# A change to a kernel

A Trainium2 kernel in raw Bass. Each change is traced through the code before it is run; then its result is given, and at the end why.

## The inputs

From the reference program:

~~~python
D_MODEL = 1024
BATCH = 1
SEQ = 512
DEPTH = 2
N_MIXERS = 2
N_A_LAYERS = (DEPTH + 1) // 2
N_B_LAYERS = DEPTH // 2
EPS = 1e-6
HG_HEADS = 6
HG_KDIM = 128
HG_VDIM = 128
HG_CHUNK = 64
HG_F = HG_HEADS * HG_KDIM
HG_V = HG_HEADS * HG_VDIM
MLA_HEADS = 6
MLA_Q_LORA = 384
MLA_KV_LORA = 256
MLA_NOPE = 128
MLA_ROPE = 64
MLA_QK = MLA_NOPE + MLA_ROPE
MLA_VDIM = 128
ROPE_THETA = 10000.0
Q_BLOCK = 128
MEM_LEN = 256
MEM_HEADS = 4
MEM_HDIM = 64
MEM_W = MEM_HEADS * MEM_HDIM
MIX_W = 768
OUT_W = MIX_W + MEM_W
HG_IN_W = 2 * HG_F + 2 * HG_V + MEM_W
MLA_IN_W = MLA_Q_LORA + MLA_KV_LORA + MLA_ROPE + MEM_W
D_FF = 2816
CONV_W = 3
DEPTH_2 = 1
CTX_LEN = 256
GRID_W = 64
W_CONV = 512
W_FNO = 512
N_FGROUPS = 4
N_HEADS = 8
HEAD_DIM = 64
W_ATTN = N_HEADS * HEAD_DIM
WIN_H = 8
WIN_W = 16
Q_BLOCK_W = 16
K_BLOCK_W = 2 * WIN_W
N_BRANCH = 3
NEG_INF = -1e30
D_IN = 4 * W_CONV + 2 * W_FNO + 4 * W_ATTN + N_BRANCH * D_MODEL
KV_LO = 4 * W_CONV + 2 * W_FNO + W_ATTN
def setup_inputs(seed=0):
    out = dict(first_inputs(seed))
    for name, value in second_inputs(seed + 1).items():
        if name != "x":
            out[name + "_2"] = value
    return out
def setup_inputs(seed=0):
    import zlib
    import numpy as np
    out = dict(_drawn_inputs(seed))
    spreads = {}
    factors = {'mix_norm_g': 3.416,
     'ffn_norm_g': 2.847,
     'mem_norm_g': 8.0,
     'mem_q_norm_g': 8.0,
     'mem_k_norm_g': 8.0,
     'conv_b': 2.941,
     'hg_lb_logits': 2.729,
     'hg_out_norm_g': 4.768,
     'mla_qa_norm_g': 8.0,
     'mla_kva_norm_g': 8.0,
     'mla_q_norm_g': 8.0,
     'mla_k_norm_g': 8.0,
     'ctx_2': 8.0,
     'c_ctx_2': 3.944,
     'norm_g_2': 5.454,
     'b_ada_2': 8.0,
     'b_in_2': 8.0,
     'b_conv_2': 64.0,
     'rpb_2': 200.0,
     'w_br_c_2': 2.769}
    for name, (base, spread) in spreads.items():
        noise = np.random.default_rng([zlib.crc32(name.encode()), seed]).standard_normal(out[name].shape)
        drawn = base * np.exp(spread * noise) if base else spread * noise
        out[name] = __import__('jax').numpy.asarray(drawn.astype(out[name].dtype))
    for name, factor in factors.items():
        out[name] = (out[name] * factor).astype(out[name].dtype)
    return out
~~~

## The kernel

This version passes the check below. Parts that the changes do not touch are left out, as marked.

~~~python
from contextlib import ExitStack
import numpy as np
import concourse.bass as bass
from concourse import mybir
from concourse.alu_op_type import AluOpType as ALU
F32, F32R, U32, I32 = mybir.dt.float32, mybir.dt.float32r, mybir.dt.uint32, mybir.dt.int32
ACT = mybir.ActivationFunctionType
AX = mybir.AxisListType.X
P, T, D, KC = 128, 512, 1024, 8
NMEM = 256
FF = 2816
FC = FF // P
# ... lines 13 to 18 left out
S_M = 0
S_Z0 = S_M + 4
S_O0 = S_Z0 + 13
S_U0 = S_O0 + 4
S_D0 = S_U0 + 22
S_Z1 = S_D0 + 16
S_UQ = S_Z1 + 4
S_UKV = S_UQ + 3
S_O1 = S_UKV + 3
S_U1 = S_O1 + 4
S_D1 = S_U1 + 22
S_QKV = S_D1 + 16
S_GC = S_QKV + 8
# ... lines 32 to 35 left out
S_F = S_BA + 2
S_GF = S_F + 4
S_BF = S_GF + 4
S_O2 = S_BF + 2
# ... lines 40 to 62 left out
class Chain:
    def __init__(self, eng, sem):
        self.eng, self.sem, self.n = eng, sem, 0
    def __call__(self, ins):
        self.n += 1
        ins.then_inc(self.sem, 1)
        self.eng.wait_ge(self.sem, self.n)
def build(nc, dr, out):
    KB = 1024
    base = 16512
    RAW, WHI, WLO, HR, XT, CONST, SCR, WORK = (base + KB * k for k in (0, 16, 32, 48, 80, 96, 106, 118))
    def at(name, off, shape, dt=F32):
# ... lines 75 to 79 left out
    hh = at("hh", HR, [P, KC, T], F32R)
    hl = at("hl", HR + 16 * KB, [P, KC, T], F32R)
# ... lines 82 to 92 left out
    def w(name, kb, shape, dt=F32):
        return at(name, WORK + int(kb * KB), shape, dt)
# ... lines 95 to 126 left out
    wq, wk, wcz, wvr = (w(n, k, [P, 4, T]) for n, k in (("wq", 0), ("wk", 8), ("wcz", 16), ("wvr", 24)))
    vtok = w("vtok", 32, [P, 8, T])
    wkc, wvc, vct = w("wkc", 48, [P, 4, NMEM]), w("wvc", 52, [P, 4, NMEM]), w("vct", 56, [P, 2, T])
    wbias = w("wbias", 60, [P, 8, 8, 48])
    wbm = w("wbm", 72, [P, 4, NMEM])
    pr2 = w("pr2", 76, [P, 3, T])
# ... lines 133 to 139 stand in the diff
    mm_ = w("mm_", 32, [P, KC, T])
    sig = w("sig", 48, [P, KC, T])
    atmp = w("atmp", 16, [P, 2, T])
    az = w("az", 20, [P, 2, T])
    acc2 = w("acc2", 24, [P, 2, T])
# ... lines 145 to 151 left out
    ps = nc.alloc_psum_tensor("ps", [P, 8, T], F32)
    def cc(name, a=0, n=None):
        return con[:, COFF[name] + a:COFF[name] + a + (n or dict(CON)[name])]
# ... lines 155 to 162 left out
    with ExitStack() as ctx:
# ... lines 164 to 166 left out
        hi_ready, lo_ready = sem("hi_ready"), sem("lo_ready")
        used = sem("used")
        emptied = sem("emptied")
        x_in, c_in, m_in = sem("x_in"), sem("c_in"), sem("m_in")
        tr, ev = sem("tr"), sem("ev")
        sq_ready, sq_added, sum_ready, rstd_ready = sem("sq_ready"), sem("sq_added"), sem("sum_ready"), sem("rstd_ready")
        msq_ready, msq_added = sem("msq_ready"), sem("msq_added")
        t_ready, thi_ready, split_done = sem("t_ready"), sem("thi_ready"), sem("split_done")
# ... lines 175 to 187 left out
        q_act, q_dve = sem("q_act"), sem("q_dve")
        ctx_in, b_in, dft_in = sem("ctx_in"), sem("b_in"), sem("dft_in")
        vt_c, vt_tr, vt_ev = sem("vt_c"), sem("vt_tr"), sem("vt_ev")
# ... lines 191 to 194 left out
        Q_MEM = 0
        Q_H0 = Q_MEM + 16
        Q_Y0 = Q_H0 + 8
        Q_F0 = Q_Y0 + 8
        Q_H1 = Q_F0 + 8
        Q_C1 = Q_H1 + 8
        Q_Y1 = Q_C1 + 5
        Q_F1 = Q_Y1 + 8
        Q_H2 = Q_F1 + 8
# ... lines 204 to 206 left out
        Q_BF = Q_BA + 4
        Q_M2 = Q_BF + 4
# ... lines 209 to 222 left out
        def _(sp):
            sp.dma_start(xtok[:], dr["x"].rearrange("a (t p) d -> p (a t) d", p=P)).then_inc(x_in, 16)
            def load(s, src):
                if s >= 2:
                    sp.wait_ge(lo_ready, s - 1)
                wd = src.shape[1]
                sp.dma_start(wraw[:, s % 2, 0:wd], src).then_inc(raw_ready[s % 2], 16)
            def load_many(s0, n, dram):
                wd = dram.shape[2]
                i0 = 0
# ... lines 233 to 235 left out
                with sp.Fori(0, (n - i0) // 2) as i:
                    for u in range(2):
                        s = s0 + i0 + u
                        src = dram[bass.ds(2 * i + (i0 + u), 1), :, :].rearrange("a p n -> (a p) n")
                        sp.wait_ge(lo_ready, 2 * i + (s - 1))
                        sp.dma_start(wraw[:, s % 2, 0:wd], src).then_inc(raw_ready[s % 2], 16)
            load_many(0, S_O0, dr["w0"])
            sp.wait_ge(used, S_O0)
            for a in range(NADA):
                if a >= 4:
                    sp.wait_ge(ada_used, a - 3)
                sp.dma_start(ada[:, a % 4, :], dr["wada"][a]).then_inc(ada_in[a % 4], 16)
# ... lines 248 to 254 left out
        def _(pe):
            mm = nc.tensor.matmul
            def three(o, wsl, asl, K, moving_w=False):
                for k in range(K):
                    for n, (a, b) in enumerate(((0, 0), (0, 1), (1, 0))):
                        l, r = (wsl(a, k), asl(b, k)) if not moving_w else (asl(b, k), wsl(a, k))
                        last = mm(o, l, r, start=(k == 0 and n == 0), stop=(k == K - 1 and n == 2))
                return last
            def wv(par, cols, width=256, off=0, n=P):
# ... lines 264 to 273 stand in the diff
                if m == 0:
                    return
                if m == 1:
                    for u in range(2):
                        s = S + i0 + u
                        pe.wait_ge(emptied, max(s - lead, S))
                        pe.wait_ge(lo_ready, s + 1)
                        body(s % 2).then_inc(used, 1)
                    return
                with pe.Fori(0, m) as i:
                    for u in range(2):
                        s = S + i0 + u
                        pe.wait_ge(emptied, 2 * i + (s - lead))
                        pe.wait_ge(lo_ready, 2 * i + (s + 1))
                        body(s % 2).then_inc(used, 1)
            def plain(par, act=None, K=8):
                a = act or hv_()
                for b in range(2):
                    last = three(ps[:, 2 * par + b, :], wv(par, 256, off=b * P), a, K)
                return last
            pe.wait_ge(c_in, 32)
            pe.wait_ge(m_in, 16)
            for n in range(4):
                if n >= 2:
                    pe.wait_ge(ev, n - 1)
                for j in range(4):
                    k, mt = 2 * n + j // 2, j % 2
                    last = nc.tensor.transpose(ps[:, 4 + n % 2, j * P:(j + 1) * P], mtok[:, mt, k * P:(k + 1) * P], cc("ident"))
                last.then_inc(tr, 1)
            pe.wait_ge(x_in, 16)
            for n in range(8):
                if n == 2:
                    pe.wait_ge(msq_added, 8)
                    mm(ps[:, 6, 0:NMEM], cc("ones"), msq[:, 2, :], start=True, stop=True).then_inc(sum_ready, 1)
                pe.wait_ge(ev, n + 3)
                for tt in range(4):
                    last = nc.tensor.transpose(ps[:, 4 + n % 2, tt * P:(tt + 1) * P], xtok[:, tt, n * P:(n + 1) * P], cc("ident"))
                last.then_inc(tr, 1)
            def norm_sum(n):
                pe.wait_ge(sq_added, 8 * n + 8)
                mm(ps[:, 7, :], cc("ones"), sqacc, start=True, stop=True).then_inc(sum_ready, 1)
            norm_sum(0)
            def mem_proj(l):
# ... lines 317 to 319 left out
                pe.wait_ge(split_done, Q_MEM + 8 * l + 8)
                pe.wait_ge(lo_ready, s + 1)
                for b in range(2):
                    last = three(ps[:, 2 * (s % 2), b * NMEM:(b + 1) * NMEM], wv(s % 2, 256, off=b * P), act, 8)
                last.then_inc(used, 1)
                s += 1
                pe.wait_ge(lo_ready, s + 1)
# ... lines 327 to 329 left out
                last.then_inc(used, 1)
# ... lines 331 to 333 left out
            def hn_sums(r, mats):
                if r >= 2:
                    pe.wait_ge(hn_rstd, r - 1)
                for j, m in enumerate(mats):
                    i = HN_AT[r] + j
                    pe.wait_ge(hn_sq, i + 1)
                    lhs, rhs = m(i)
                    mm(ps[:, 4 + r % 2, :], lhs, rhs, start=(j == 0), stop=(j == len(mats) - 1)).then_inc(hn_mm, 1)
            def whole(name):
# ... lines 343 to 350 stand in the diff
                                 lambda a, k: (hh, hl)[a][:, k, tt * P:(tt + 1) * P], 8, moving_w=True)
                return last
            slot_loop(S_Z0 + 6, 3, tok_major)
            slot_loop(S_Z0 + 9, 4, plain)
# ... lines 355 to 364 left out
            for hf in range(2):
                pe.wait_ge(g_dve, 3)
                if hf == 0:
                    pe.wait_ge(emptied, S_O0)
# ... lines 369 to 393 left out
                    last = nc.tensor.transpose(ps[:, n % 2, c * P:(c + 1) * P], hKL[:, n, c * P:(c + 1) * P], cc("ident"))
# ... lines 395 to 436 left out
                            last = nc.tensor.transpose(ps[:, b, j * P:(j + 1) * P], prs[kind][:, u % 3, j * P:(j + 1) * P], cc("ident"))
# ... lines 438 to 446 left out
            def mem_attention(l, q, kmm, vmm):
# ... lines 448 to 451 left out
                def pv(g, b):
                    for h in (2 * g, 2 * g + 1):
                        for c in range(2):
                            last = mm(ps[64 * (h % 2):64 * (h % 2) + 64, b, :], vmm[:, c, h * 64:(h + 1) * 64],
                                      pts[l][h % 2][:, c, :], start=(c == 0), stop=(c == 1))
                    return last
                prs["mem"] = (pr0, pr1)[l]
                r = (H_QM0, H_QM1)[l]
                attention("mem", (A_M0, A_M1)[l], (G_M0, G_M1)[l], scores, pv, lambda: pe.wait_ge(hn_done, r + 2))
# ... lines 461 to 472 stand in the diff
                    for n in range(2):
                        s = S_D + 2 * n
                        pe.wait_ge(emptied, 4 * i + (s - 2))
                        for hf in range(2):
                            pe.wait_ge(lo_ready, 4 * i + (s + hf + 1))
                            par = (s + hf) % 2
                            for k in range(11):
                                for m, (a, b) in enumerate(((0, 0), (0, 1), (1, 0))):
                                    last = mm(ps[:, n, :], (whi, wlo)[a][:, par, k * P:(k + 1) * P],
                                              (gh, gl)[b][:, 11 * hf + k, :],
                                              start=(hf == 0 and k == 0 and m == 0), stop=(hf == 1 and k == 10 and m == 2))
# ... lines 484 to 491 stand in the diff
            def uq(par):
                for b in range(3):
                    last = three(ps[:, b, :], wv(par, 384, off=b * P), hv_(), 3)
                return last
            slot_loop(S_UQ, 3, uq, lead=0)
            pe.wait_ge(split_done, Q_C1 + 5)
# ... lines 498 to 505 left out
            def half(h, rhs):
                r = slice(64 * (h % 2), 64 * (h % 2) + 64)
                return lambda i: (con[r, COFF["ones"]:COFF["ones"] + P], rhs[r, :])
            for h in range(HH):
                hn_sums(H_Q1 + h, [whole("ones"), half(h, sqr[:, 0, :])])
                if h % 2 == 1:
# ... lines 512 to 514 left out
                    mm(ps[:, 6, :], cc("rot"), mqr[:, h // 2, :], start=True, stop=True).then_inc(rot_mm, 1)
            pe.wait_ge(kq_ready, 1)
            pe.wait_ge(rot_rd, 3)
            mm(ps[:, 6, :], cc("rot"), z1[:, 5, :], start=True, stop=True).then_inc(rot_mm, 1)
# ... lines 519 to 530 left out
            def mla_pv(h, b):
                for i in range(4):
                    t = slice(i * P, (i + 1) * P)
                    for j in range(i + 1):
                        last = mm(ps[:, b, t], mv[:, j, h * P:(h + 1) * P], pt1[h % 2][:, j, t], start=(j == 0), stop=(j == i))
# ... lines 536 to 581 stand in the diff
                q = wq[r, h // 2, cb * P:(cb + 1) * P]
                ks = wk[r, h // 2, :].rearrange("p (r c) -> p r c", c=64)[:, :, KCS[cb]:KCS[cb] + 32]
                mm(ps[:, b, 0:256].rearrange("p (r c) -> p r c", c=32), q, ks, start=True, stop=True)
                return mm(ps[:, b, 256:512], q, wkc[r, h // 2, :], start=True, stop=True)
# ... lines 586 to 594 left out
            def win_ready():
                pe.wait_ge(vt_ev, 12)
                pe.wait_ge(emptied, S_GC)
# ... lines 598 to 600 left out
            def branch(S, q):
                pe.wait_ge(split_done, q + 4)
                for s in (S, S + 1):
                    pe.wait_ge(emptied, max(S, s - 1))
                    pe.wait_ge(lo_ready, s + 1)
                    for b in range(4):
                        last = three(ps[:, 4 * (s % 2) + b, :], wv(s % 2, 512, off=b * P),
                                     lambda a, k: (bh, bl)[a][:, k, :], 4)
                    last.then_inc(used, 1)
# ... lines 610 to 624 left out
            for g in range(4):
# ... lines 626 to 628 left out
                for tt in range(4):
                    for i in range(2):
                        last = mm(ps[:, 6 + g % 2, :], xc[:, tt, g, i * P:(i + 1) * P], dft[:, 4 * i + tt, :],
                                  start=(tt == 0 and i == 0), stop=(tt == 3 and i == 1))
# ... lines 633 to 640 stand in the diff
                tt, q = n // 2, n % 2
                if n >= 2:
                    pe.wait_ge(y_ev, n - 1)
                for i in range(4):
                    k = 4 * q + i
                    last = nc.tensor.transpose(ps[:, n % 2, i * P:(i + 1) * P], yT[:, k, tt * P:(tt + 1) * P], cc("ident"))
                last.then_inc(y_tr, 1)
        @block.gpsimd
        def _(pool):
            def lo(s, i=None):
                n = s + 1 if i is None else 2 * i + (s + 1)
                pool.wait_ge(hi_ready, n)
                nc.gpsimd.tensor_tensor(wlo[:, s % 2, :], wraw[:, s % 2, :], whi[:, s % 2, :].bitcast(F32),
                                        ALU.subtract).then_inc(lo_ready, 1)
# ... lines 655 to 672 left out
            for n in range(32):
                cb, h = n // 8, n % 8
                if n == 0:
                    pool.wait_ge(b_in, 128)
                if n >= 4:
                    pool.wait_ge(mx_ready, A_W + n - 3)
                off = (0, -8, -8, -16)[cb] + 16
# ... lines 680 to 684 left out
        def _(act):
            A = nc.scalar.activation
            link = Chain(act, ch_act)
            state = {"conv": 0, "q": 0, "ada": False}
            act.dma_start(con[:], dr["con"]).then_inc(c_in, 16)
            act.dma_start(vec[:], dr["vec"]).then_inc(c_in, 16)
            act.dma_start(mtok[:], dr["mem"].rearrange("a (t p) d -> p (a t) d", p=P)).then_inc(m_in, 16)
            nc.scalar.preload_act_table_set("natural_log_exp_and_others")
            def conv(s, i=None, step=2):
                k = 0 if i is None else i
                h = step // 2
                if s >= 2 or i is not None:
                    act.wait_ge(used, k * step + (s - 1))
                act.wait_ge(raw_ready[s % 2], k * (16 * h) + 16 * (s // 2 + 1))
                A(whi[:, s % 2, :], wraw[:, s % 2, :], ACT.Copy).then_inc(hi_ready, 1)
            def conv_upto(n):
                while state["conv"] <= min(n, NS - 1):
                    conv(state["conv"])
                    state["conv"] += 1
            def hi(dst, src=None, wd=T):
                q = state["q"]
                act.wait_ge(t_ready, q + 1)
                A(dst, (src if src is not None else tb[q % 2])[:, 0:wd], ACT.Copy).then_inc(thi_ready, 1)
                state["q"] += 1
            def squares(n, wait):
                for k in range(8):
# ... lines 711 to 714 left out
                    A(tb[k % 2], xT[:, k, :], ACT.Square).then_inc(sq_ready, 1)
            def rnorm(i, src, dst, scale, eps):
                act.wait_ge(sum_ready, i + 1)
                link(A(dst, src, ACT.Ln, bias=eps, scale=scale))
                A(dst, dst, ACT.Exp, scale=-0.5).then_inc(rstd_ready, 1)
# ... lines 720 to 722 left out
            for n in range(8):
                act.wait_ge(ev, n // 2 + 1)
                if n >= 2:
                    act.wait_ge(msq_added, n - 1)
# ... lines 727 to 744 left out
            def hn_ln(r, scale, eps):
# ... lines 746 to 749 left out
                A(rstd, rstd, ACT.Exp, scale=-0.5).then_inc(hn_rstd, 1)
# ... lines 751 to 757 left out
            act.wait_ge(emptied, S_Z0 + 3)
            A(cs, vv("cc", 0, 16), ACT.Silu).then_inc(ada_cs, 1)
            A(hq[:], hq[:], ACT.Silu).then_inc(g_act, 1)
            act.wait_ge(emptied, S_Z0 + 13)
            A(hgate[:], hgate[:], ACT.Silu).then_inc(g_act, 1)
            A(hk[:], hk[:], ACT.Sigmoid).then_inc(g_act, 1)
            nc.scalar.preload_act_table_set("natural_log_exp_and_others")
            act.wait_ge(g_dve, 1)
            A(lbx[:, 0:18], lbx[:, 0:18], ACT.Exp).then_inc(g_act, 1)
            act.wait_ge(g_dve, 2)
            A(hE[:], hb[:], ACT.Ln).then_inc(g_act, 1)
            for j in range(14):
                hf = j % 2
                act.wait_ge(lv_d, j + 1)
                A(hE[:, 3 * hf:3 * hf + 3, :], hE[:, 3 * hf:3 * hf + 3, :], ACT.Exp).then_inc(lv_e, 1)
            act.wait_ge(lv_d, 15)
            A(hE[:], hE[:], ACT.Exp).then_inc(lv_e, 1)
            act.wait_ge(st_k, 1)
            A(hE[:], hb[:], ACT.Exp).then_inc(lv_e, 1)
# ... lines 777 to 779 left out
            for n in range(HH):
                act.wait_ge(st_tr, n + 1)
                A(hkT[:, n, :, :], ps[:, n % 2, 0:3 * P].rearrange("p (c k) -> p c k", k=P), ACT.Copy).then_inc(st_tc, 1)
# ... lines 783 to 791 left out
            def attention(kind, U0, G0, prb, evac, pvbuf, chunk=None):
                us = units(kind)
                for n in range(len(us) + 4):
# ... lines 795 to 802 left out
                    if 2 <= n < len(us) + 2:
# ... lines 804 to 806 left out
                        w_ = pvbuf(m)
                        if w_:
                            act.wait_ge(pv_done, w_)
                        dst, src = evac(m, ps[:, (7, 3)[u % 2], :])
                        A(dst, src, ACT.Copy).then_inc(pt_ready, 1)
# ... lines 812 to 820 left out
            def out_proj(S, n):
                conv_upto(S + 1)
                conv_upto(S + 2)
                for j in range(4):
                    conv_upto(S + j + 1)
                    act.wait_ge(emptied, S + j + 1)
                    for k in (2 * j, 2 * j + 1):
                        i = 8 * n + k
                        act.wait_ge(sq_added, i - 1)
                        A(tb[k % 2], xT[:, k, :], ACT.Square).then_inc(sq_ready, 1)
            out_proj(S_O0, 1)
            nc.scalar.preload_act_table_set("natural_log_exp_and_others")
            rnorm(2, ps[:, 7, :], rstd, 1.0 / D, cc("e1"))
            for k in range(8):
                hi(hh[:, k, :])
# ... lines 836 to 848 stand in the diff
                            wc = cw + 88 + 22 * ab + u
                            A(scr[:, 2 * u + ab, :], ps[:, 2 * par + ab, :], ACT.Identity, bias=vec[:, bass.ds(2 * i + col, 1)],
                              scale=vec[:, bass.ds(2 * i + wc, 1)]).then_inc(f_acc, 1)
                        act.wait_ge(f_conv, 2 * i + (b0 + u + 1))
                        A(scr[:, 2 * u, :], scr[:, 2 * u, :], ACT.Silu).then_inc(f_silu, 1)
# ... lines 854 to 860 stand in the diff
                        conv_upto(S + 2 * k + j)
                    act.wait_ge(emptied, S + 2 * k + 2)
                    i = 8 * n + k
                    act.wait_ge(sq_added, i - 1)
                    A(tb[k % 2], xT[:, k, :], ACT.Square).then_inc(sq_ready, 1)
            ffn_up(S_U0, 0)
            ffn_down(S_D0, 2)
            act.wait_ge(used, S_Z1)
            act.dma_start(posi[:], bass.AP(tensor=dr["pos"].tensor, offset=0, ap=[[0, P], [1, T]])).then_inc(pos_in, 16)
# ... lines 870 to 874 left out
            for j, dst in enumerate((sinT, cosT)):
                act.wait_ge(rp_d, j + 1)
                A(dst[:], posf[:, j, :], ACT.Sin).then_inc(rp_a, 1)
# ... lines 878 to 880 left out
            hn_sq_(H_C1, [(lambda j=j: act.wait_ge(emptied, S_Z1 + j // 2 + 1), z1[:, j, :]) for j in range(3)])
            hn_sq_(H_C1 + 1, [(lambda j=j: act.wait_ge(emptied, S_Z1 + 3), z1[:, 3 + j, :]) for j in range(2)])
# ... lines 883 to 891 left out
            act.wait_ge(emptied, S_O1)
            act.wait_ge(split_done, Q_C1 + 5)
            for h in range(HH):
# ... lines 895 to 897 left out
                A(sqr[r, 0, :], mqr[r, h // 2, :], ACT.Square).then_inc(hn_sq, 1)
                hn_ln(H_Q1 + h, 1.0, cc("e192"))
            for h in range(HH):
                hn_sq_(H_K1 + h, [(None, mkn[:, h, :])])
                act.wait_ge(hn_mm, HN_AT[H_K1 + h])
                A(sqr[0:64, 1, :], posf[0:64, 0, :], ACT.Square).then_inc(hn_sq, 1)
# ... lines 904 to 916 left out
            rnorm(4, ps[:, 7, :], rstd, 1.0 / D, cc("e1"))
            for k in range(8):
                hi(hh[:, k, :])
            ffn_up(S_U1, 1)
            ffn_down(S_D1, 4)
            nc.scalar.preload_act_table_set("natural_log_exp_and_others")
            act.wait_ge(used, S_QKV)
            act.dma_start(ctok[:], dr["ctx"].rearrange("a (t p) d -> p (a t) d", p=P)).then_inc(ctx_in, 16)
            for r in range(8):
                act.dma_start(wbias[r * 16:r * 16 + 16, :, :, :].rearrange("p a b c -> p (a b) c"),
                              dr["rpb"][:, (7 - r) * 8:(7 - r) * 8 + 64, :]).then_inc(b_in, 16)
# ... lines 928 to 963 stand in the diff
                for j in range(4):
                    conv_upto(S + j + 1)
                    act.wait_ge(emptied, S + j + 1)
                    A(sig[:, 2 * j:2 * j + 2, :], sig[:, 2 * j:2 * j + 2, :], ACT.Sigmoid).then_inc(q_act, 1)
                conv_upto(S + 5)
            gates(S_GC, 1)
            conv_upto(S_A)
            for j in range(4):
# ... lines 972 to 974 left out
                A(az[:, j % 2, :], az[:, j % 2, :], ACT.Silu).then_inc(q_act, 1)
# ... lines 976 to 981 left out
            act.dma_start(dft[:], dr["dft"].rearrange("a (t p) d -> p (a t) d", p=P)).then_inc(dft_in, 16)
            act.dma_start(dcc[:], dr["dcc"]).then_inc(dft_in, 16)
            act.wait_ge(emptied, S_F + 4)
            A(fz[:], fz[:], ACT.Silu).then_inc(q_act, 1)
# ... lines 986 to 996 left out
        def _(dve):
            V = nc.vector
            TT, TS, STT = V.tensor_tensor, V.tensor_scalar, V.scalar_tensor_tensor
            link = Chain(dve, ch_dve)
            state = {"q": 0, "pend": None}
            def flush():
                if state["pend"] is None:
                    return
                q, src, dh, dl = state["pend"]
                dve.wait_ge(thi_ready, q + 1)
                TT(dl, src, dh.bitcast(F32), ALU.subtract).then_inc(split_done, 1)
                state["pend"] = None
            def split(emit, dh, dl, src=None, wd=T):
                q = state["q"]
                t = (src if src is not None else tb[q % 2])[:, 0:wd]
                if q >= 2:
                    dve.wait_ge(split_done, q - 1)
                emit(t).then_inc(t_ready, 1)
                state["q"] += 1
                flush()
                state["pend"] = (q, t, dh, dl)
            def add_sq(n, k):
                i = 8 * n + k
                dve.wait_ge(sq_ready, i + 1)
                if k:
                    dve.wait_ge(sq_added, i)
                    TT(sqacc, sqacc, tb[k % 2], ALU.add).then_inc(sq_added, 1)
                else:
                    V.tensor_copy(sqacc, tb[k % 2]).then_inc(sq_added, 1)
                if k == 7:
                    dve.wait_ge(sq_added, i + 1)
            def add_msq(buf, n, k):
                i = 8 * n + k
                dve.wait_ge(msq_ready, i + 1)
                if k:
                    dve.wait_ge(msq_added, i)
                    TT(buf[:, 2, :], buf[:, 2, :], buf[:, k % 2, :], ALU.add).then_inc(msq_added, 1)
                else:
                    V.tensor_copy(buf[:, 2, :], buf[:, k % 2, :]).then_inc(msq_added, 1)
            for n in range(4):
                dve.wait_ge(tr, n + 1)
                V.tensor_copy(memT[:, 2 * n:2 * n + 2, :].rearrange("p a b -> p (a b)"), ps[:, 4 + n % 2, :]).then_inc(ev, 1)
            for k in range(8):
                add_msq(msq, 0, k)
            for n in range(8):
                dve.wait_ge(tr, 4 + n + 1)
                V.tensor_copy(xT[:, n, :], ps[:, 4 + n % 2, :]).then_inc(ev, 1)
# ... lines 1044 to 1059 left out
            def empty(s):
                dve.wait_ge(used, s + 1)
            def bank(s, b):
                return ps[:, 2 * (s % 2) + b, :]
# ... lines 1064 to 1070 left out
            def hn_apply(r, ops):
                dve.wait_ge(hn_rstd, r + 1)
                for n, (dst, src, g) in enumerate(ops):
                    ins = STT(out=dst, in0=src, scalar=g, in1=rstd, op0=ALU.mult, op1=ALU.mult)
# ... lines 1075 to 1132 left out
            for j in range(14):
# ... lines 1134 to 1143 left out
                def copies(j):
# ... lines 1145 to 1150 left out
                    for h3 in range(3):
                        hd = 3 * hf + h3
                        o = h3 * 256
                        for c in range(4):
                            src = ps[:, 3 * hf + o // 512, o % 512 + 64 * c:o % 512 + 64 * c + 64].rearrange("p (g t) -> p g t", t=h)
# ... lines 1156 to 1170 left out
            for n in range(HH):
                dve.wait_ge(st_kv, n + 1)
                for c in range(3):
                    kvp = ps[:, 2 + n % 2, c * P:(c + 1) * P]
                    if c == 0:
                        ins = copy(hS[:, 0, n, :], kvp)
                    else:
                        ins = STT(out=hS[:, c, n, :], in0=hS[:, c - 1, n, :], scalar=hE[:, n, c * P + P - 1:c * P + P], in1=kvp,
# ... lines 1179 to 1296 left out
            for j in range(2):
# ... lines 1298 to 1305 left out
                TS(r_, r_, 3.1415925, -3.1415925, ALU.min, ALU.max).then_inc(rp_d, 1)
# ... lines 1307 to 1311 left out
            for r, (c0, nn, g) in enumerate(((0, 3, "qa"), (3, 2, "kva"))):
# ... lines 1313 to 1317 left out
                dve.wait_ge(split_done, state["q"])
# ... lines 1319 to 1321 left out
            TS(z1[:, 5, :], z1[:, 5, :], vv("knr"), None, ALU.mult).then_inc(kq_ready, 1)
            for s in range(S_UQ, S_UKV):
# ... lines 1324 to 1327 left out
                V.tensor_copy(mqr[:, p, :], ps[:, 2, :]).then_inc(emptied, 1)
# ... lines 1329 to 1337 left out
            def rope(x, r):
                dve.wait_ge(rot_mm, r + 1)
                TT(rtmp[:, 0, :], ps[:, 6, :], sinT[:], ALU.mult).then_inc(rot_rd, 1)
# ... lines 1341 to 1367 left out
            def norm_mod(i, src, rs, K, c, dh, dl, wd):
                dve.wait_ge(rstd_ready, i)
                for k in range(8):
                    def emit(t):
                        link(STT(out=t, in0=src[:, k, :], scalar=gsc[:, 2 * k + c:2 * k + c + 1], in1=rs, op0=ALU.mult, op1=ALU.mult))
                        return TS(t, t, mod[:, 2 * k + c:2 * k + c + 1], None, ALU.add)
# ... lines 1374 to 1384 stand in the diff
            for s in (S_QKV, S_QKV + 1):
                empty(s)
                for b in range(2):
                    j = 2 * (s - S_QKV) + b
                    for cb in range(4):
                        last = TS(wq[:, j, cb * P:(cb + 1) * P].rearrange("p (r q) -> p r q", q=16),
# ... lines 1391 to 1420 stand in the diff
                y = wcz[:, hp, :].rearrange("p (r c q) -> p r c q", c=4, q=16)[:, :, cb, :]
                TT(y, ps[:, b, 0:P].rearrange("p (r q) -> p r q", q=16), y, ALU.mult).then_inc(o_read, 1)
            attention("win", A_W, G_W, pr2, win_take)
            dve.wait_ge(o_read, 16)
            for j in range(4):
                split(lambda t: copy(t, wcz[:, j, :]), bh[:, j, :], bl[:, j, :])
            flush()
            def gates(S, bb):
                for j in range(4):
                    empty(S + j)
# ... lines 1431 to 1437 stand in the diff
                    for b in range(4):
                        k = 4 * (s - S) + b
                        o = ps[:, 4 * (s % 2) + b, :]
                        if first:
                            last = TT(mm_[:, k, :], o, sig[:, k, :], ALU.mult)
# ... lines 1443 to 1449 stand in the diff
            branch(S_BC, 5, True)
            for j in range(4):
                s = S_A + 2 * j
                p_ = atmp[:, 0, :]
                empty(s)
                link(TS(atmp[:, 1, :], bank(s, 0), bcol(B_AC + j), None, ALU.add))
                STT(out=p_, in0=bank(s, 1), scalar=bcol(B_AX + j), in1=atmp[:, 1, :], op0=ALU.add, op1=ALU.mult).then_inc(emptied, 1)
# ... lines 1457 to 1463 left out
                TS(az[:, j % 2, :], bank(s + 1, 1), bcol(B_AZ + j), None, ALU.add).then_inc(emptied, 1)
                dve.wait_ge(q_act, 5 + j + 1)
# ... lines 1466 to 1469 left out
            for s in range(S_F, S_F + 4):
                j0 = s - S_F
# ... lines 1472 to 1476 left out
            for n in range(8):
                g, q = n // 2, n % 2
                dve.wait_ge(df_mm, n + 1)
                TS(xc[:, 2 * q:2 * q + 2, g, :], ps[:, 4 + n % 2, :].rearrange("p (a b) -> p a b", b=256), 1.0 / 256, None,
                   ALU.mult).then_inc(df_ev, 1)
            dve.wait_ge(q_act, 14)
            for g in range(4):
                dve.wait_ge(df_mm, 8 + g + 1)
# ... lines 1485 to 1494 stand in the diff
            for k in range(8):
                last = STT(out=yT[:, k, :], in0=xT[:, k, :], scalar=vv("fin", k), in1=rstd, op0=ALU.mult, op1=ALU.mult)
            last.then_inc(yn_ready, 1)
            for n in range(8):
                tt, q = n // 2, n % 2
                dve.wait_ge(y_tr, n + 1)
                V.tensor_copy(ytok[:, tt, q * T:(q + 1) * T], ps[:, n % 2, :]).then_inc(y_ev, 1)
def slots(wm, K, cols):
    n = wm.shape[1] // cols
    return np.ascontiguousarray(wm.reshape(K, P, n, cols).transpose(2, 1, 0, 3).reshape(n, P, K * cols))
# ... lines 1505 to 1509 left out
    return slots(np.concatenate([x, y], axis=2).reshape(-1, 2 * n * P), 8, 256)
# ... lines 1511 to 1537 left out
    return np.concatenate([c[n] for n, _ in CON], axis=1)
def layout(i):
# ... lines 1540 to 1549 left out
    uq = np.concatenate([uq[:, :, :, 0:128].reshape(384, 3, 256), uq[:, :, :, 128:192].reshape(384, 3, 128)], axis=2)
    ukv = i["mla_w_ukv"][0].reshape(256, 3, 2, 2, 128).transpose(0, 1, 3, 2, 4)
    d["w1"] = np.concatenate([slots(z, 8, 256), padded(slots(uq.reshape(384, 1152), 3, 384)),
                              padded(slots(ukv.reshape(256, 1536), 2, 512))] + out_up(1))
# ... lines 1554 to 1560 stand in the diff
    d["wada"] = slots(i["w_ada_2"][0], 8, 256)
    r = i["rpb_2"][0].transpose(1, 0, 2)
    r = np.pad(r, ((0, 0), (0, 0), (16, 17))).reshape(120, 64)
    d["rpb"] = np.stack([r[:, 15 - q:63 - q] for q in range(16)])
    twice = lambda v: np.concatenate([v, v]).reshape(P, 1)
# ... lines 1566 to 1586 left out
def kernel(**inputs):
# ... lines 1588 to 1590 left out
    arrays, dr = {}, {}
    for name, a in layout({k: np.asarray(v) for k, v in inputs.items()}).items():
        a = np.ascontiguousarray(a)
        arrays["in_" + name] = a
        dr[name] = nc.dram_tensor("in_" + name, a.shape, mybir.dt.from_np(a.dtype), kind="ExternalInput").ap()
# ... lines 1596 to 1598 left out
~~~

## The check

Each version is built for the chip and then run in the instruction-level simulator with its race detector on. The run must end, and the outputs must be finite and agree with the reference within bounds. A version can fail by a data race, a semaphore race, a deadlock, NaN or inf, wrong values, a read of memory that it has not written, or a refusal by the build. The simulator fills memory that was never written with NaN and refuses most reads of bytes that still belong to an earlier tile.

## Change 1, to the kernel above

~~~diff
--- before.py
+++ after.py
@@ -133,7 +133,7 @@
     ptw = w("ptw", 24, [P, 4, 4, P])
     vtmp = w("vtmp", 76, [P, 2, D])
     ctok = w("ctok", 76, [P, 2, D])
-    ctxT = w("ctxT", 16, [P, KC, NMEM])
+    ctxT = w("ctxT", 48, [P, KC, NMEM])
     ch, cl = w("ch", 32, [P, KC, NMEM], F32R), w("cl", 40, [P, KC, NMEM], F32R)
     csq = w("csq", 84, [P, 3, NMEM])
     bh, bl = w("bh", 0, [P, 4, T], F32R), w("bl", 8, [P, 4, T], F32R)
@@ -264,10 +264,26 @@
                 return lambda a, k: (whi, wlo)[a][:, par, k * cols + off:k * cols + off + n]
             def hv_(k0=0):
                 return lambda a, k: (hh, hl)[a][:, k0 + k, :]
-            def slot_loop(S, n, body, lead=1):
+            def first_slot(S, q):
+                pe.wait_ge(lo_ready, S + 1)
+                for k in range(8):
+                    pe.wait_ge(split_done, q + k + 1)
+                    for b in range(2):
+                        o, w_ = ps[:, 2 * (S % 2) + b, :], wv(S % 2, 256, off=b * P)
+                        mm(o, w_(0, k), hh[:, k, :], start=(k == 0), stop=False)
+                        mm(o, w_(0, k), hl[:, k, :], start=False, stop=False)
+                        last = mm(o, w_(1, k), hh[:, k, :], start=False, stop=(k == 7))
+                last.then_inc(used, 1)
+            def slot_loop(S, n, body, lead=1, q=None):
                 pe.wait_ge(emptied, S)
                 i0 = n % 2
-                if i0:
+                if q is not None:
+                    first_slot(S, q)
+                    if not i0:
+                        pe.wait_ge(lo_ready, S + 2)
+                        body((S + 1) % 2).then_inc(used, 1)
+                        i0 = 2
+                elif i0:
                     pe.wait_ge(lo_ready, S + 1)
                     body(S % 2).then_inc(used, 1)
                 m = (n - i0) // 2
@@ -343,8 +359,7 @@
                 return lambda i: (cc(name), sqbuf(i))
             for l in range(2):
                 hn_sums(H_KM + l, [whole("b64")])
-            pe.wait_ge(split_done, Q_H0 + 8)
-            slot_loop(S_Z0, 6, plain)
+            slot_loop(S_Z0, 6, plain, q=Q_H0)
             def tok_major(par):
                 for tt in range(4):
                     last = three(ps[:, 2 * par + tt // 2, (tt % 2) * 256:(tt % 2) * 256 + 256], wv(par, 256, n=256),
@@ -461,12 +476,10 @@
             pts = [pt0, pt1]
             pe.wait_ge(mod_ready, 1)
             mem_attention(0, qm0, km0, vm0)
-            pe.wait_ge(split_done, Q_Y0 + 8)
-            slot_loop(S_O0, 4, plain)
+            slot_loop(S_O0, 4, plain, q=Q_Y0)
             norm_sum(1)
             def ffn(S_U, S_D, q, layer):
-                pe.wait_ge(split_done, q + 8)
-                slot_loop(S_U, 22, plain)
+                slot_loop(S_U, 22, plain, q=q)
                 pe.wait_ge(f_lo, 22 * layer + 22)
                 pe.wait_ge(emptied, S_D)
                 with pe.Fori(0, 4) as i:
@@ -484,8 +497,7 @@
                             last.then_inc(used, 1)
             ffn(S_U0, S_D0, Q_F0, 0)
             norm_sum(2)
-            pe.wait_ge(split_done, Q_H1 + 8)
-            slot_loop(S_Z1, 4, plain)
+            slot_loop(S_Z1, 4, plain, q=Q_H1)
             hn_sums(H_C1, [whole("ones")] * 3)
             hn_sums(H_C1 + 1, [whole("ones")] * 2)
             pe.wait_ge(split_done, Q_C1 + 3)
@@ -536,46 +548,53 @@
                 return last
             attention("mla", A_MLA, G_MLA, mla_scores, mla_pv, lambda: pe.wait_ge(hn_done, H_QM1 + 2))
             mem_attention(1, z1[:, 6:8, :], km1, vm1)
-            pe.wait_ge(split_done, Q_Y1 + 8)
-            slot_loop(S_O1, 4, plain)
+            slot_loop(S_O1, 4, plain, q=Q_Y1)
             norm_sum(3)
             ffn(S_U1, S_D1, Q_F1, 1)
             norm_sum(4)
-            pe.wait_ge(ctx_in, 16)
-            for n in range(4):
+            def ctx_tr(n):
                 if n >= 2:
                     pe.wait_ge(ev, 12 + n - 1)
                 for j in range(4):
                     k, mt = 2 * n + j // 2, j % 2
                     last = nc.tensor.transpose(ps[:, 4 + n % 2, j * P:(j + 1) * P], ctok[:, mt, k * P:(k + 1) * P], cc("ident"))
                 last.then_inc(tr, 1)
-            pe.wait_ge(split_done, Q_H2 + 8)
-            slot_loop(S_QKV, 2, plain)
+            pe.wait_ge(ctx_in, 16)
+            ctx_tr(0)
+            ctx_tr(1)
+            slot_loop(S_QKV, 2, plain, q=Q_H2)
+            ctx_tr(2)
+            ctx_tr(3)
+            pe.wait_ge(lo_ready, S_QKV + 3)
+            pe.wait_ge(emptied, S_QKV + 1)
+            plain(S_QKV % 2).then_inc(used, 1)
             pe.wait_ge(msq_added, 16)
             mm(ps[:, 6, 0:NMEM], cc("ones"), csq[:, 2, :], start=True, stop=True).then_inc(sum_ready, 1)
+            pe.wait_ge(lo_ready, S_QKV + 4)
+            pe.wait_ge(emptied, S_QKV + 2)
+            plain((S_QKV + 1) % 2).then_inc(used, 1)
             pe.wait_ge(split_done, Q_CTX + 8)
             def kv(par):
                 for b in range(2):
                     three(ps[:, 4 + par, b * NMEM:(b + 1) * NMEM], wv(par, 256, off=b * P),
                           lambda a, k: (ch, cl)[a][:, k, :], 8)
                 return plain(par)
-            slot_loop(S_QKV + 2, 4, kv)
-            pe.wait_ge(emptied, S_QKV + 6)
-            for j in range(4):
-                pe.wait_ge(vt_c, j + 1)
-                for q in range(2):
-                    n = 3 * j + q
-                    if n >= 3:
-                        pe.wait_ge(vt_ev, n - 2)
-                    for i in range(4):
-                        last = nc.tensor.transpose(ps[:, 4 + q, i * P:(i + 1) * P], vtmp[:, j % 2, (4 * q + i) * P:(4 * q + i + 1) * P], cc("ident"))
-                    last.then_inc(vt_tr, 1)
-                if j >= 1:
-                    pe.wait_ge(vt_ev, 3 * j)
-                for i in range(2):
-                    last = nc.tensor.transpose(ps[:, 6, i * P:(i + 1) * P], wvc[:, j, i * P:(i + 1) * P], cc("ident"))
-                last.then_inc(vt_tr, 1)
-            slot_loop(S_QKV + 6, 2, plain)
+            slot_loop(S_QKV + 4, 2, kv)
+            for u in range(2):
+                s = S_QKV + 6 + u
+                pe.wait_ge(emptied, s - 1)
+                pe.wait_ge(lo_ready, s + 1)
+                kv(s % 2).then_inc(used, 1)
+                for j in (2 * u, 2 * u + 1):
+                    pe.wait_ge(vt_c, j + 1)
+                    for q in range(3):
+                        n = 3 * j + q
+                        if n >= 2:
+                            pe.wait_ge(vt_ev, n - 1)
+                        for i in range(4 if q < 2 else 2):
+                            src = vtmp[:, j % 2, (4 * q + i) * P:(4 * q + i + 1) * P] if q < 2 else wvc[:, j, i * P:(i + 1) * P]
+                            last = nc.tensor.transpose(ps[:, 6 + n % 2, i * P:(i + 1) * P], src, cc("ident"))
+                        last.then_inc(vt_tr, 1)
             def win_scores(n, b):
                 cb, h = n // 8, n % 8
                 r = slice(64 * (h % 2), 64 * (h % 2) + 64)
@@ -633,8 +652,7 @@
                 last.then_inc(df_mm, 1)
             slot_loop(S_GF, 4, plain)
             branch(S_BF, Q_BF)
-            pe.wait_ge(split_done, Q_M2 + 8)
-            slot_loop(S_O2, 4, plain)
+            slot_loop(S_O2, 4, plain, q=Q_M2)
             norm_sum(5)
             pe.wait_ge(yn_ready, 1)
             for n in range(8):
@@ -836,13 +854,12 @@
             def ffn_up(S, layer):
                 cw, cb = VOFF[f"cw{layer}"], VOFF[f"cb{layer}"]
                 b0 = 22 * layer
-                assert state["conv"] == S + 1
+                conv_upto(S + 1)
                 with act.Fori(0, 11) as i:
                     for u in range(2):
                         s = S + u
                         par = s % 2
-                        conv(s + 1, i)
-                        act.wait_ge(used, 2 * i + (s + 1))
+                        conv(s + 2, i)
                         act.wait_ge(f_lo, 2 * i + b0)
                         for ab in range(2):
                             col = cb + 22 * ab + u
@@ -854,7 +871,7 @@
                         act.wait_ge(f_g, 2 * i + (b0 + u + 1))
                         A(gh[:].rearrange("p c t -> p (c t)")[:, bass.ds((2 * i + u) * T, T)], scr[:, 2 * u, :],
                           ACT.Copy).then_inc(f_hi, 1)
-                state["conv"] = S + 23
+                state["conv"] = S + 24
             def ffn_down(S, n):
                 for k in range(8):
                     for j in (1, 2):
@@ -928,36 +945,38 @@
             rnorm(5, ps[:, 7, :], rstd, 1.0 / D, cc("e1"))
             for k in range(8):
                 hi(hh[:, k, :])
-            for n in range(8):
-                act.wait_ge(ev, 12 + n // 2 + 1)
-                act.wait_ge(msq_added, 8 + n - 1)
-                A(csq[:, n % 2, :], ctxT[:, n, :], ACT.Square).then_inc(msq_ready, 1)
+            def ctx_squares(half):
+                for n in range(4 * half, 4 * half + 4):
+                    act.wait_ge(ev, 12 + n // 2 + 1)
+                    act.wait_ge(msq_added, 8 + n - 1)
+                    A(csq[:, n % 2, :], ctxT[:, n, :], ACT.Square).then_inc(msq_ready, 1)
             conv_upto(S_QKV + 1)
+            ctx_squares(0)
             conv_upto(S_QKV + 2)
+            conv_upto(S_QKV + 3)
+            ctx_squares(1)
+            conv_upto(S_QKV + 4)
             rnorm(6, ps[:, 6, 0:NMEM], csq[:, 2, :], 1.0 / D, cc("e1"))
             for k in range(8):
                 hi(ch[:, k, :], wd=NMEM)
-            for s in range(S_QKV + 3, S_QKV + 7):
+            for s in range(S_QKV + 5, S_QKV + 8):
                 conv_upto(s)
+            act.wait_ge(emptied, S_QKV + 6)
             for j in range(4):
-                act.wait_ge(emptied, S_QKV + 6)
                 if j >= 2:
+                    conv_upto(S_QKV + 8)
                     act.wait_ge(vt_tr, 3 * (j - 2) + 2)
                 for cb in range(4):
                     src = wvr[:, j, :].rearrange("p (r c) -> p r c", c=64)[:, :, KCS[cb]:KCS[cb] + 32]
                     last = A(vtmp[:, j % 2, cb * 256:(cb + 1) * 256].rearrange("p (r c) -> p r c", c=32), src, ACT.Copy)
                 last.then_inc(vt_c, 1)
-            conv_upto(S_QKV + 7)
-            conv_upto(S_QKV + 8)
-            act.wait_ge(emptied, S_QKV + 8)
             A(wcz[:], wcz[:], ACT.Silu).then_inc(q_act, 1)
             nc.scalar.preload_act_table_set("natural_log_exp_and_others")
-            conv_upto(S_GC)
+            conv_upto(S_GC + 1)
             act.wait_ge(vt_ev, 12)
             def win_evac(m, b):
                 return ptw[:, (A_W + m) % 4, :, :], b.rearrange("p (c t) -> p c t", t=P)
             attention("win", A_W, G_W, pr2, win_evac, lambda m: G_W + m // 2 - 1 if m >= 4 else G_W)
-            conv_upto(S_GC + 1)
             for j in range(4):
                 hi(bh[:, j, :])
             def gates(S, n0):
@@ -1374,11 +1393,13 @@
                     split(emit, dh[:, k, :], dl[:, k, :], wd=wd)
                 flush()
             norm_mod(6, xT, rstd, 8, 0, hh, hl, T)
-            for n in range(4):
-                dve.wait_ge(tr, 12 + n + 1)
-                V.tensor_copy(ctxT[:, 2 * n:2 * n + 2, :].rearrange("p a b -> p (a b)"), ps[:, 4 + n % 2, :]).then_inc(ev, 1)
-            for k in range(8):
-                add_msq(csq, 1, k)
+            def ctx_in_half(half):
+                for n in (2 * half, 2 * half + 1):
+                    dve.wait_ge(tr, 12 + n + 1)
+                    V.tensor_copy(ctxT[:, 2 * n:2 * n + 2, :].rearrange("p a b -> p (a b)"), ps[:, 4 + n % 2, :]).then_inc(ev, 1)
+                for k in range(4 * half, 4 * half + 4):
+                    add_msq(csq, 1, k)
+            ctx_in_half(0)
             def bcol(n):
                 return vv("bin", n)
             B_AX, B_AB, B_AC, B_AZ, B_FU, B_FZ, B_Q, B_K, B_V, B_CZ, B_GA, B_GF, B_GC = 0, 4, 8, 12, 16, 20, 24, 28, 32, 36, 40, 48, 56
@@ -1391,30 +1412,36 @@
                                   bank(s, b).rearrange("p (r c q) -> p r c q", c=4, q=16)[:, :, cb, :],
                                   bcol(B_Q + j), 0.125, ALU.add, ALU.mult)
                 last.then_inc(emptied, 1)
+            ctx_in_half(1)
+            def take_cz(u):
+                s = S_QKV + 2 + u
+                empty(s)
+                for b in range(2):
+                    last = TS(wcz[:, 2 * u + b, :], bank(s, b), bcol(B_CZ + 2 * u + b), None, ALU.add)
+                last.then_inc(emptied, 1)
+            take_cz(0)
             norm_mod(7, ctxT, csq[:, 2, :], 8, 1, ch, cl, NMEM)
-            for s in range(S_QKV + 2, S_QKV + 6):
-                j0 = s - S_QKV - 2
+            take_cz(1)
+            def take_kv(s, lat, cxt, bb):
                 empty(s)
-                lat, cxt, bb = (wk, wkc, B_K) if j0 < 2 else (wvr, wvc, B_V)
                 for b in range(2):
-                    j = 2 * (j0 % 2) + b
+                    j = 2 * ((s - S_QKV) % 2) + b
                     TS(lat[:, j, :], bank(s, b), bcol(bb + j), None, ALU.add)
                     last = TS(cxt[:, j, :], ps[:, 4 + s % 2, b * NMEM:(b + 1) * NMEM], bcol(bb + j), None, ALU.add)
                 last.then_inc(emptied, 1)
-            for j in range(4):
-                for q in range(3):
-                    dve.wait_ge(vt_tr, 3 * j + q + 1)
-                    if q < 2:
-                        last = V.tensor_copy(vtok[:, 4 * q:4 * q + 4, j * P:(j + 1) * P], ps[:, 4 + q, :].rearrange("p (a b) -> p a b", b=P))
-                    else:
-                        last = V.tensor_copy(vct[:, :, j * P:(j + 1) * P], ps[:, 6, 0:256].rearrange("p (a b) -> p a b", b=P))
-                    last.then_inc(vt_ev, 1)
-            for s in (S_QKV + 6, S_QKV + 7):
-                empty(s)
-                for b in range(2):
-                    j = 2 * (s - S_QKV - 6) + b
-                    last = TS(wcz[:, j, :], bank(s, b), bcol(B_CZ + j), None, ALU.add)
-                last.then_inc(emptied, 1)
+            take_kv(S_QKV + 4, wvr, wvc, B_V)
+            take_kv(S_QKV + 5, wvr, wvc, B_V)
+            for u in range(2):
+                take_kv(S_QKV + 6 + u, wk, wkc, B_K)
+                for j in (2 * u, 2 * u + 1):
+                    for q in range(3):
+                        n = 3 * j + q
+                        dve.wait_ge(vt_tr, n + 1)
+                        if q < 2:
+                            last = V.tensor_copy(vtok[:, 4 * q:4 * q + 4, j * P:(j + 1) * P], ps[:, 6 + n % 2, :].rearrange("p (a b) -> p a b", b=P))
+                        else:
+                            last = V.tensor_copy(vct[:, :, j * P:(j + 1) * P], ps[:, 6 + n % 2, 0:256].rearrange("p (a b) -> p a b", b=P))
+                        last.then_inc(vt_ev, 1)
             dve.wait_ge(q_act, 1)
             def win_take(g, b):
                 cb, hp = g // 4, g % 4
@@ -1431,7 +1458,7 @@
                     for b in range(2):
                         last = TS(sig[:, 2 * j + b, :], bank(S + j, b), bcol(bb + 2 * j + b), None, ALU.add)
                     last.then_inc(emptied, 1)
-            def branch(S, n, first, add=True):
+            def branch(S, n, first):
                 dve.wait_ge(q_act, n)
                 for s in (S, S + 1):
                     empty(s)
@@ -1443,7 +1470,7 @@
                         else:
                             last = TT(sig[:, k, :], o, sig[:, k, :], ALU.mult)
                     last.then_inc(emptied, 1)
-                if not first and add:
+                if not first:
                     dve.wait_ge(emptied, S + 2)
                     link(TT(mm_[:], mm_[:], sig[:], ALU.add))
             gates(S_GC, B_GC)
@@ -1485,10 +1512,18 @@
                 split(lambda t: TT(t, ps[:, 6 + g % 2, :], fz[:, g, :], ALU.mult), bh[:, g, :], bl[:, g, :])
             flush()
             gates(S_GF, B_GF)
-            branch(S_BF, 18, False, add=False)
-            dve.wait_ge(emptied, S_BF + 2)
-            for k in range(8):
-                split(lambda t: TT(t, mm_[:, k, :], sig[:, k, :], ALU.add), hh[:, k, :], hl[:, k, :])
+            dve.wait_ge(q_act, 18)
+            for s in (S_BF, S_BF + 1):
+                empty(s)
+                for b in range(4):
+                    k = 4 * (s - S_BF) + b
+                    ins = TT(sig[:, k, :], ps[:, 4 * (s % 2) + b, :], sig[:, k, :], ALU.mult)
+                    if b == 3:
+                        ins.then_inc(emptied, 1)
+                        dve.wait_ge(emptied, s + 1)
+                    else:
+                        link(ins)
+                    split(lambda t: TT(t, mm_[:, k, :], sig[:, k, :], ALU.add), hh[:, k, :], hl[:, k, :])
             flush()
             out_proj(S_O2, 5, gate=lambda k: mod[:, 32 + 2 * k:33 + 2 * k])
             dve.wait_ge(rstd_ready, 8)
@@ -1554,7 +1589,7 @@
     w2 = i["w_in_2"][0]
     br = lambda n: slots(i[n][0], 4, 512)
     conv = np.stack([paired(w2, 1024, 0, 4), paired(w2, 512, 1536, 4)], axis=1).reshape(8, P, SLOT)
-    d["w2"] = np.concatenate([slots(w2[:, 3072:5120], 8, 256), slots(w2[:, 7168:8192], 8, 256), br("w_br_c_2"),
+    d["w2"] = np.concatenate([*(slots(w2[:, a:a + 512], 8, 256) for a in (3072, 4608, 4096, 3584)), slots(w2[:, 7168:8192], 8, 256), br("w_br_c_2"),
                               conv, slots(w2[:, 5120:6144], 8, 256), br("w_br_a_2"),
                               slots(w2[:, 2048:3072], 8, 256), slots(w2[:, 6144:7168], 8, 256), br("w_br_f_2"),
                               slots(i["w_out_2"][0], 8, 256)])
~~~

### Trace

1. Hunks in order.
- `ctxT` moves from WORK+16 KB to WORK+48 KB.
- PE gains `first_slot` and a `q=` path in `slot_loop`, replacing the 8-step `split_done` waits at Z0, O0, U, Z1, O1, QKV and O2.
- PE context stage: `ctx_tr` is split around the q slots. Slots S+2, S+3 (S = S_QKV) become `plain`, S+4, S+5 `kv`, then S+6, S+7 `kv`, each followed by V transposes into banks 6 and 7.
- ACT `ffn_up` converts one slot further ahead; context squares are halved; `vtmp` copies and conv order move.
- DVE: `ctx_in_half`, `take_cz`, `take_kv`, V evacuations interleaved per `u`; the last branch interleaves its multiplies with the splits, per k.
- Host: `w2` column order becomes 3072, 4608, 4096, 3584.

2. `first_slot` at S. Banks 2*(S%2) and 2*(S%2)+1 each hold one group: k=0 starts, k=7 stops on the third matmul. Does interleaving two groups break accumulation? The Trainium skill's PSUM page says a `first_mm` clears only its own 2 KiB bank, and the groups sit in different banks, so no. k waits for `split_done >= q+k+1`. `flush` increments that on the `dl` write, itself after `thi_ready`, so hh[k] and hl[k] are both written. Closed by `pe.wait_ge(split_done, q + k + 1)`.

3. `slot_loop` trip counts with `q`. For n=4, i0=2, m=1: slots S+2 and S+3 wait emptied S+1 and S+2. For n=6, m=2; for n=22, m=10, last slot S+21. For n=2, m=0, return. Slot S+1 uses the other bank pair and waits lo_ready S+2. Used counts stay n per call. Closed.

4. `ffn_up`. `conv_upto(S + 1)` converts S+1; S is converted already. Trip i, u converts slot S+u+2+2i and waits `used >= 2*i + s+1`, where conv's own wait is `k * step + (s - 1)` with s+2 passed, which is s+1. That is the wait the deleted line made, so the bank read after it is still ordered. Last trip i=10, u=1 converts S+23, and `state["conv"] = S + 24` agrees. The raw count rises 16 per trip for each parity, as one load of each parity is made. Closed.

5. Host order against slots: S, S+1 = 3072 (q); S+2, S+3 = 4608 (cz); S+4, S+5 = 4096 (v); S+6, S+7 = 3584 (k). DVE takes q, cz, `B_V`, `B_K` in that order. `2*((s - S_QKV) % 2)` gives j=0 then 2. Matches.

6. Is there a deadlock in the context stage? PE runs ctx_tr(0), (1) after ctx_in, q slots S, S+1, ctx_tr(2) (ev 13), ctx_tr(3) (ev 14), slot S+2 (emptied S+1), then msq_added 16. DVE half 0 gives ev 13, 14 and needs squares(0), which ACT issues after conv S+1. ACT conv S+2 and S+3 need used S+1 and S+2, both met. squares(1) needs ev 15, 16 from DVE half 1, after q. Then msq_added 16, sum_ready, conv S+4 (used S+3), rnorm 6, norm_mod 7, split_done Q_CTX+8. Slots S+4, S+5 need emptied S+4, given by take_cz(1). ACT then waits emptied S+6 from take_kv(S+5). At j=2, conv S+8 needs used S+7, from kv(S+6), then vt_tr 2. Every wait has an earlier supplier, so no cycle.

7. `ctxT` at 48..56 KB lies on `wkc` (48..52) and `wvc` (52..56). Are those written while ctxT is read? The first writer is take_kv(S+4), after norm_mod 7 on the same DVE, whose STT reads pass through `link` with a wait. ACT's squares reads precede rnorm 6. Closed. `wcz` at 16..24 is now written before norm_mod 7, and ctxT is no longer there. Closed.

8. The interleaved V stage has other tenants: `ch` is 8*256*4 = 8 KB at 32..40, `cl` 8 KB at 40..48, and `vtok` is 8*512*4 = 16 KB at 32..48. So `vtok` covers all of ch and cl. Previously every `kv` slot was finished before the transposes. Who reads ch and cl after the first vtok write now? PE at u=1 runs `kv(s % 2)` for S+7, whose lambda reads `(ch, cl)[a][:, k, :]`.

9. Run by hand. u=0: PE does kv(S+6), then j=0 and 1, n=0..5. DVE waits used S+7 in take_kv(S+6), so the copies cannot disturb kv(S+6). It then copies n=0 and 1 (j=0) and n=3 and 4 (j=1) into vtok. n=0 writes rows 0..3, columns 0..127: bytes 32K..32K+512, then 34K and so on, which is `ch[:, 0, 0:128]`, `ch[:, 2, 0:128]` and on. n=4 writes rows 4..7, columns 128..255: from 40K+512 to 41K, 42K+512 and on, which is `cl[:, 0, 128:256]`, `cl[:, 2, 128:256]` and on.

10. Which waits order these against kv(S+7)? PE's last wait in u=0 is at n=5, `vt_ev >= 4`, covering copies n=0..3. n=4's copy raises vt_ev to 5, which PE does not await before kv(S+7). The other waits: `emptied >= s - 1` = S+6, which take_kv(S+5) already met; `lo_ready >= S+8`, from Pool behind conv(S+7), which ACT issued before any vtmp copy. Neither passes through the n=4 copy. So VectorE's write of cl and TensorE's read of cl are unordered. In time they meet: the n=4 copy begins once vt_tr reaches 5, while PE does only two small transposes before kv(S+7), whose second matmul reads `cl[:, 0, :]`.

11. On top of that, copies n=0, 1 and 3 are certain to land before kv(S+7), so its ch and cl operands hold V tokens and the context keys of `wkc[:, 2:4]` come out wrong on every schedule. That is finite and would surface only at the output comparison.

12. The rest. Banks 6 and 7 for the transposes: n>=2 waits vt_ev n-1, so the reader two back is done; bank 6's sum was read by rnorm 6 before `ch`. vtmp j=2 waits vt_tr 2, the transposes of j=0 with q=0 and 1, its only readers. In the last branch, sig[k] is waited (link or emptied) before the split reads it. These close.

13. Ranking. The unordered vtok write over cl against the kv(S+7) read is met during the run; the wrong keys follow only at the end. The forecast is a data race reported by the detector, with wrong values as the alternative if it did not stop there.

Verdict before the run: it fails with a data race (chance of passing: 3 in 100).

### Result

The version read memory that it had not written, or went out of bounds.

~~~text
RuntimeError: Attempt to read data for sbuf tensor ch_121 (id: 78) accessed memory that's potentially conflicting with
  - vtok_110 (line 75, 
~~~

## Trying a fix

Steps 8 to 11 found this fault. The message's `ch_121` (id: 78) is the operand that `kv` reads for slot S_QKV + 7, and `vtok_110` (line 75) is the V-token tensor of the early copies. Putting both `kv` slots before the transposes frees those bytes; WORK shows no spare 16 KB.

~~~diff
--- before.py
+++ after.py
@@ -586,14 +586,14 @@
                 pe.wait_ge(lo_ready, s + 1)
                 kv(s % 2).then_inc(used, 1)
-                for j in (2 * u, 2 * u + 1):
-                    pe.wait_ge(vt_c, j + 1)
-                    for q in range(3):
-                        n = 3 * j + q
-                        if n >= 2:
-                            pe.wait_ge(vt_ev, n - 1)
-                        for i in range(4 if q < 2 else 2):
-                            src = vtmp[:, j % 2, (4 * q + i) * P:(4 * q + i + 1) * P] if q < 2 else wvc[:, j, i * P:(i + 1) * P]
-                            last = nc.tensor.transpose(ps[:, 6 + n % 2, i * P:(i + 1) * P], src, cc("ident"))
-                        last.then_inc(vt_tr, 1)
+            for j in range(4):
+                pe.wait_ge(vt_c, j + 1)
+                for q in range(3):
+                    n = 3 * j + q
+                    if n >= 2:
+                        pe.wait_ge(vt_ev, n - 1)
+                    for i in range(4 if q < 2 else 2):
+                        src = vtmp[:, j % 2, (4 * q + i) * P:(4 * q + i + 1) * P] if q < 2 else wvc[:, j, i * P:(i + 1) * P]
+                        last = nc.tensor.transpose(ps[:, 6 + n % 2, i * P:(i + 1) * P], src, cc("ident"))
+                    last.then_inc(vt_tr, 1)
             def win_scores(n, b):
                 cb, h = n // 8, n % 8
~~~

Every `vtok` copy now waits on `vt_tr`, raised after both `kv` slots have read `ch` and `cl`. Slot S_QKV + 7 needs only `emptied` S_QKV + 6 and its `lo_ready`, so it cannot wait on a V copy. VectorE may still copy j = 0 and 1 before emptying that slot, because the transposes use banks 6 and 7, and all counts stay the same. The remaining risk is a later fault hidden by this one, such as in the fused last branch. Chance of passing: 88 in 100.

The patched version passed the check.

The pass confirms that with both `kv` slots ahead of the V transposes, no read of `ch` or `cl` is refused; the patched version was not run on a chip. It cures the fault by ordering the last reads before the first `vtok` copy. It gives up placing the transposes of j=0 and 1 between the two K slots on TensorE. "WORK shows no spare 16 KB" speaks for the printed placements alone; others are left out.

## Why change 1 failed

The deciding rule is the check's own: most reads of bytes that still belong to an earlier tile are refused, even when a wait orders the overwrite before that read. Before the change, `slot_loop(S_QKV + 2, 4, kv)` and `pe.wait_ge(emptied, S_QKV + 6)` stood ahead of every V transpose. On a chip V tokens would enter the keys in `wkc[:, 2:4]` (not run); the code settles that harm.

The trace in hindsight. Steps 8 to 10 reached the real overlap. Steps 11 and 13 went wrong about how it would show. Step 11 says that the overwritten operand "would surface only at the output comparison", though the check states that it refuses most reads of bytes that still belong to an earlier tile.

Step 13 then put the race on `cl` first. Step 10 itself places that read in the "second matmul". `three` begins with `(0, 0)`, so the first matmul of `kv` takes `whi` and `ch[:, 0, :]`. Bytes there were rewritten by copy n=0 and, in columns 128..255, by copy n=3, and `vt_ev >= 4` orders both before it. That certain fault comes one matmul earlier than the read that meets the unordered n=4 write over `cl[:, 0, 128:256]`.

The race on `cl` follows from the printed waits, but no run shows it. The patched version does not have it, since every `vtok` copy waits for a transpose that TensorE issues after both `kv` slots.

To carry over. When a change interleaves a stage's writes with the last reads of a buffer at the same hand-set address, compare byte ranges and ask which overwrite a wait already orders before the read. An ordered overwrite is no race, but the check refuses most such reads as reads of another tile's bytes.
